# A change to a kernel

A Trainium2 kernel in raw Bass. Each change is traced through the code before it is run; then its result is given, and at the end why.

## The inputs

From the reference program:

~~~python
D_MODEL = 1024
BATCH = 1
SEQ = 1024
DEPTH = 2
DEC_BATCH = 8
DEC_SEQ = 8
PAST_LEN = 8192
PAGE_SIZE = 128
N_AB_LAYERS = (DEPTH + 1) // 2
N_CD_LAYERS = DEPTH // 2
D_A = D_MODEL // 2
CONV_A = 3
N_HEADS_B = 8
NOPE_DIM = 64
ROPE_DIM = 32
V_DIM = 64
Q_RANK = 384
KV_RANK = 256
ROPE_THETA = 10000.0
Q_BLOCK = 128
D_C = D_MODEL // 2
CONV_C = 31
D_D = D_MODEL // 2
G_D = 8
CHUNK = 128
D_FF = ((8 * D_MODEL // 3 + 255) // 256) * 256
D_IN_AB = 3 * D_A + Q_RANK + KV_RANK + ROPE_DIM
D_MIX_AB = D_A + N_HEADS_B * V_DIM
D_IN_CD = 2 * D_C + 2 * D_D
D_MIX_CD = D_C + D_D
EPS = 1e-6
NEG_INF = -1e30
SCALE_B = (NOPE_DIM + ROPE_DIM) ** -0.5
kernel_name = 'hybrid_shortconv_mla_conformer_gmlp_step'
~~~

The reference program's inputs, by name, type and shape:

~~~text
x_prompt: float32 [1, 1024, 1024]
x_sample: float32 [8, 8, 1024]
cache_ckv: float32 [1, 640, 128, 256]
cache_kpe: float32 [1, 640, 128, 32]
state_conv_a: float32 [1, 8, 2, 512]
state_conv_c: float32 [1, 8, 30, 512]
page_table: int32 [8, 64]
c_prompt: float32 [1, 1024]
c_sample: float32 [8, 1024]
w_mod: float32 [2, 1024, 6144]
b_mod: float32 [2, 6144]
norm_mix_pre: float32 [2, 1024]
norm_mix_post: float32 [2, 1024]
norm_ffn_pre: float32 [2, 1024]
norm_ffn_post: float32 [2, 1024]
w_in_ab: float32 [1, 1024, 2208]
conv_a_w: float32 [1, 3, 512]
q_norm: float32 [1, 384]
w_q_up: float32 [1, 384, 768]
kv_norm: float32 [1, 256]
w_kv_up: float32 [1, 256, 1024]
w_out_ab: float32 [1, 1024, 1024]
w_in_cd: float32 [1, 1024, 2048]
conv_c_w: float32 [1, 31, 512]
conv_c_b: float32 [1, 512]
ln_c_g: float32 [1, 512]
ln_c_b: float32 [1, 512]
ln_v_g: float32 [1, 512]
ln_v_b: float32 [1, 512]
w_spatial: float32 [1, 8, 128, 128]
b_spatial: float32 [1, 8, 128]
w_out_cd: float32 [1, 1024, 1024]
w_ffn_gate: float32 [2, 1024, 2816]
w_ffn_up: float32 [2, 1024, 2816]
w_ffn_down: float32 [2, 2816, 1024]
~~~

## The kernel

This version passes the check below. Parts that the changes do not touch are left out, as marked.

~~~python
from contextlib import ExitStack
import numpy as np
import concourse.bass as bass
from concourse import mybir
ALU = mybir.AluOpType
ACT = mybir.ActivationFunctionType
AX = mybir.AxisListType
F32 = mybir.dt.float32
F32R = mybir.dt.float32r
I32 = mybir.dt.int32
ds = bass.ds
P = 128
D = 1024
KD = D // P
NPR = 1024
NB, NT = 8, 8
NSA = NB * NT
T = NPR + NSA
Q = T // 4
DA = 512
KA = DA // P
NH, NOPE, ROPE, VD = 8, 64, 32, 64
QR, KR = 384, 256
QH = NOPE + ROPE
# ... lines 25 to 34 left out
SCALE = float(QH) ** -0.5
NEG = -1e30
G4 = 4
NPAIR = NB // 2
# ... lines 39 to 47 left out
M_SHM, M_SCM, M_GM, M_SHF, M_SCF, M_GF = 0, 8, 16, 24, 32, 40
NM = 48
# ... lines 50 to 127 left out
        ins = pe.matmul(c.ps[32 * q:32 * q + 32, bank, 0:Q], c.ones[:, 0:32], sq[:, q * Q:(q + 1) * Q],
                        start=start, stop=stop, skip_group_check=True)
# ... lines 130 to 132 left out
        ins = pe.matmul(c.ps[:, bank + q, 0:Q], c.first_rows[32 * q:32 * q + 32, :], packed[32 * q:32 * q + 32, :],
                        start=True, stop=True)
# ... lines 135 to 144 left out
        self.computed, self.emptied, self.passed = sems(nc, cm, "computed", "emptied", "passed")
# ... lines 146 to 151 left out
    def hi(self, act, u, turn, n, m=P):
# ... lines 153 to 155 left out
    def lo(self, pool, u, turn, m=P):
# ... lines 157 to 167 left out
    def products(self, pe, u, turn, n, HS, m=P):
# ... lines 169 to 171 left out
def three_pass(pe, ps, bank, w, HS, K, col, m, k0=0, k1=None):
# ... lines 173 to 184 left out
class Units:
    P1 = 4 * KD
    LAST = 48 * (NGRP - 1)
    SEAM = LAST + 4 * KD
    END = SEAM + 48
# ... lines 190 to 213 left out
def stage_tail(c, HS, l, w_out, spill, nxt, out, ring, split, w_ahead):
    nc = c.nc
    Y = c.Y
# ... lines 217 to 221 left out
    with Stage(nc) as cm:
# ... lines 223 to 230 left out
        sg = tile(nc, cm, "sg", [P, T])
# ... lines 232 to 247 left out
        sig_done, gated, hid_hi, hid_lo, y_set, f_squared, f_taken, turned, o_copied = sems(
            nc, cm, "sig_done", "gated", "hid_hi", "hid_lo", "y_set", "f_squared", "f_taken", "turned", "o_copied")
# ... lines 250 to 265 left out
        def bank(n):
            return c.ps[:, n % NB6, 0:Q]
        def qs(q):
            return slice(q * Q, (q + 1) * Q)
# ... lines 270 to 513 left out
        def _(act):
            def to_hi(t, slot, u, turn, done):
                if done is not None:
                    act.wait_ge(computed, done)
                act.wait_ge(w_in[u], 16 * turn + 16)
                act.activation(slots[slot][:, 0, :], raw[u][:, :], ACT.Copy).then_inc(w_hi, 1)
# ... lines 520 to 581 left out
            def scaled_high(q, k):
# ... lines 583 to 586 left out
                t, bias, scale = h_next[k % 4][:, 0:n], c.mod[:, m + shift + k, 0:1], c.mod[:, m + part + k, 0:1]
# ... lines 588 to 672 left out
            with act.Fori(1, NGRP - 1) as i:
                def sigmoids(f):
# ... lines 675 to 732 left out
            def next_high(k):
                layer, part, shift = nxt
                act.wait_ge(h_made, 32 + 24 + k + 1)
                act.activation(HS[:, 0, k, 3 * Q:NPR], h_next[k % 4][:, 0:QP], ACT.Identity,
                               bias=c.mod[:, NM * layer + shift + k, 0:1]).then_inc(h_hi, 1)
# ... lines 738 to 763 left out
        def _(pool):
            def to_lo(t, slot, u):
                pool.wait_ge(w_hi, t + 1)
                pool.tensor_tensor(slots[slot][:, 1, :], raw[u][:, :], slots[slot][:, 0, :].bitcast(F32), ALU.subtract
                                   ).then_inc(w_lo, 1)
# ... lines 769 to 839 left out
        def _(dve):
# ... lines 841 to 879 left out
            def fold(p, q):
                j = 4 * p + q
                dve.wait_ge(x_acc, 4 * j + 3)
                dve.tensor_tensor(x_sum[:, 0:Q], x_sum[:, 0:Q], x_sum[:, Q:2 * Q], ALU.add).then_inc(x_acc, 1)
# ... lines 884 to 1020 left out
            def finish(d, q):
                n = U.close(d, q)
                dve.wait_ge(computed, n + 1)
                dve.tensor_tensor(Y[:, d, qs(q)], Y[:, d, qs(q)], bank(n), ALU.add).then_inc(y_set, 1)
                dve.wait_ge(y_set, 8 * q + d + 1)
                dve.sem_inc(freed_dve, 1)
# ... lines 1027 to 1116 left out
MW = 512
# ... lines 1118 to 1123 left out
        ins = pe.matmul(c.ps[CP * kk:CP * kk + CP, bank, :], c.cpad[:, k0 + kk, :], panel[:, kk, :], start=start, stop=stop,
                        skip_group_check=True)
# ... lines 1126 to 1128 left out
def stage_begin(c, X, spill, x_spilled):
    nc = c.nc
    with Stage(nc) as cm:
# ... lines 1132 to 1144 left out
        square = panel[3][:, 0:D // MW, :].rearrange("p k n -> p (k n)")
# ... lines 1146 to 1175 left out
        def _(sp):
# ... lines 1177 to 1199 left out
        def _(pool):
# ... lines 1201 to 1208 left out
        def _(act):
# ... lines 1210 to 1243 left out
        def _(pe):
# ... lines 1245 to 1299 left out
        def _(dve):
# ... lines 1301 to 1347 left out
FRONT = ([("cq", s) for s in range(3)] + [("ckv", s) for s in range(2)] + [("kpe", 0)]
         + [("gi", 0), ("xa", 0), ("gi", 1), ("xa", 1), ("go", 0), ("gi", 2), ("xa", 2), ("go", 1), ("gi", 3), ("xa", 3),
            ("go", 2), ("go", 3)])
def front_column(t):
    kind, s = FRONT[t]
# ... lines 1353 to 1355 left out
def stage_front(c, HS, ya, cq, ckv, kq, tab, ctok, spill, x_spilled):
# ... lines 1357 to 1360 left out
    NFT = len(FRONT)
    NSL, NBK = 4, 5
    N = 4 * NFT
    NTL = NPR // P + 1
    units = [(t, q) for q in range(4) for t in range(NSL)] + [(t, q) for t in range(NSL, NFT) for q in range(4)]
    at = {u: n for n, u in enumerate(units)}
    by_act = [FRONT[t][0] not in ("xa", "go") for t, q in units]
    freed_count = [sum(b == by_act[n] for b in by_act[:n + 1]) for n in range(N)]
# ... lines 1369 to 1377 left out
    with Stage(nc) as cm:
# ... lines 1379 to 1384 left out
        last_t = tile(nc, cm, "z_last_t", [18, DA])
# ... lines 1386 to 1401 left out
        (p_half, p_copied, p_turned, p_summed, p_set, conv_step, last_set, last_turned, last_out, stored) = sems(
            nc, cm, "p_half", "p_copied", "p_turned", "p_summed", "p_set", "conv_step", "last_set", "last_turned",
            "last_out", "stored")
        block = cm.enter_context(nc.Block())
        def qs(q):
            return slice(q * Q, (q + 1) * Q)
        def bank(n):
            return c.ps[:, n % NBK, 0:Q]
        def wait_free(eng, n):
            eng.wait_ge(freed_act if by_act[n] else freed_dve, freed_count[n])
# ... lines 1412 to 1417 left out
        def _(sp):
# ... lines 1419 to 1461 left out
        def _(pe):
# ... lines 1463 to 1535 left out
        def _(act):
# ... lines 1537 to 1539 left out
            def high(q, k):
                n = Q if q < 3 else QP
                act.wait_ge(h_made, 8 * q + k + 1)
                t, bias, scale = hr[k % 4][:, 0:n], c.mod[:, M_SHM + k, 0:1], c.mod[:, M_SCM + k, 0:1]
                act.activation(HS[:, 0, k, q * Q:q * Q + n], t, ACT.Identity, bias=bias, scale=scale)
                act.activation(t, t, ACT.Identity, bias=bias, scale=scale).then_inc(h_hi, 1)
            def to_hi(t):
                if t >= 4:
                    act.wait_ge(computed, hi_after[t] + 1)
                act.wait_ge(w_in[t % 2], 16 * (t // 2 - 1) + 16)
                act.activation(w[t % NSL][:, 0, :], raw[t % 2][:, :], ACT.Copy).then_inc(w_hi, 1)
            def empty(n):
                t, q = units[n]
                kind, s = FRONT[t]
                act.wait_ge(computed, n + 1)
                if kind in ("cq", "ckv"):
                    width = QR if kind == "cq" else KR
                    if s == 0:
                        dst = ss[kind == "ckv"][:, qs(q)]
                    else:
# ... lines 1560 to 1564 left out
                        dst = sq[m % 2]
                    act.activation(dst, bank(n), ACT.Square, scale=width ** -0.5).then_inc(squared, 1)
                    dst = (cq if kind == "cq" else ckv)[:, s, qs(q)]
# ... lines 1568 to 1586 left out
            def copy_tokens(t):
# ... lines 1588 to 1591 left out
                dst = ct[t % 2][:, :] if t < NTL - 1 else ctok[:, :]
# ... lines 1593 to 1620 left out
        def _(pool):
# ... lines 1622 to 1626 left out
            def to_lo(t):
                pool.wait_ge(w_hi, t - 1)
                pool.tensor_tensor(w[t % NSL][:, 1, :], raw[t % 2][:, :], w[t % NSL][:, 0, :].bitcast(F32), ALU.subtract
                                   ).then_inc(w_lo, 1)
            def add(n):
# ... lines 1632 to 1636 left out
                acc = ss[t == 4][:, qs(q)]
# ... lines 1638 to 1651 left out
        def _(dve):
# ... lines 1653 to 1680 left out
            def invert(j):
                r = ss[j // 4][:, qs(j % 4)]
                dve.wait_ge(rooted, j + 1)
                dve.reciprocal(r, r).then_inc(inverse, 1)
# ... lines 1685 to 1698 left out
            def conv(j):
                step = Link(dve, conv_step, STEPS * j)
                yj = ya[:, j, :]
                def tap(n):
                    m = R_CA + KA * n + j
                    return c.par[:, 1, m:m + 1]
# ... lines 1705 to 1718 left out
            def empty(n):
                t, q = units[n]
                kind, s = FRONT[t]
# ... lines 1722 to 1775 left out
def stage_attention(c, cq, ckv, kq, tab, yb, qlat, qpe):
    nc = c.nc
    NQ = NPR // P
    NU = NH * NQ
    NP2 = NU // 2
    with Stage(nc) as cm:
# ... lines 1782 to 1812 left out
        def _(sp):
# ... lines 1814 to 1820 left out
        def _(pe):
# ... lines 1822 to 1914 left out
        def _(act):
# ... lines 1916 to 1954 left out
        def _(dve):
# ... lines 1956 to 1992 left out
            def invert(u):
                s = st[u % 4]
                dve.wait_ge(exped, u + 1)
                dve.reciprocal(s[:, 3:4], s[:, 2:3]).then_inc(inverted, 1)
# ... lines 1997 to 2007 left out
        def _(pool):
# ... lines 2009 to 2015 left out
            for r in range(4):
                pool.tensor_copy(qpe[32 * r:32 * r + 32, :, :, :],
                                 qa[64:96, :, NPR:T].rearrange("p h (b t) -> p b h t", b=NB)).then_inc(qpe_set, 1)
# ... lines 2019 to 2024 left out
def stage_paged(c, ckv, kq, ctok, qlat, qpe, yb, ring, w_next):
# ... lines 2026 to 2031 left out
    with Stage(nc) as cm:
# ... lines 2033 to 2042 left out
        acc = tile(nc, cm, "acc_all", [P, NPAIR, KR])
# ... lines 2044 to 2050 left out
        w_hi, w_lo = sems(nc, cm, "w_hi", "w_lo")
# ... lines 2052 to 2070 left out
        def _(sp):
# ... lines 2072 to 2074 left out
        def _(pool):
            for g in range(G):
                if g - NPB - 2 in AHEAD:
                    t = AHEAD.index(g - NPB - 2)
                    pool.wait_ge(w_hi, t + 1)
                    pool.tensor_tensor(ring[1][:, t, 1, :], ring[0][t][:, :], ring[1][:, t, 0, :].bitcast(F32), ALU.subtract
                                       ).then_inc(w_lo, 1)
# ... lines 2082 to 2098 left out
        def _(pe):
# ... lines 2100 to 2123 left out
            def scores(g):
# ... lines 2125 to 2137 left out
                for j in range(2):
                    for r in range(2):
                        rows = slice(64 * r, 64 * r + 64)
# ... lines 2141 to 2206 left out
        def _(act):
            def copy_t(g):
# ... lines 2209 to 2214 left out
                act.activation(kT[u][:, :, :].rearrange("p e n -> p (e n)"), KT_, ACT.Copy).then_inc(ct_act, 1)
            def copy_p(g):
# ... lines 2217 to 2220 left out
                act.activation(pt[u][:, :], PT_, ACT.Copy).then_inc(pt_set, 1)
# ... lines 2222 to 2231 left out
            for i in range(NPAIR):
                act.activation(own_p[:, i, :], own[:, i * NSA:(i + 1) * NSA], ACT.Exp, bias=own_b[:, i:i + 1],
                               scale=SCALE, accum_out=ls[:, i:i + 1]).then_inc(own_exped, 1)
            act.wait_ge(own_turned, 1)
            act.activation(own_pt[:, :, :].rearrange("p i r -> p (i r)"), ownT, ACT.Copy).then_inc(own_copied, 1)
            copy_t(0)
            copy_t(1)
            for g in range(G):
# ... lines 2240 to 2243 left out
                if g in AHEAD:
                    t = AHEAD.index(g)
                    act.wait_ge(w_in[t], 16)
                    act.activation(ring[1][:, t, 0, :], ring[0][t][:, :], ACT.Copy).then_inc(w_hi, 1)
        @block.vector
        def _(dve):
# ... lines 2250 to 2255 left out
            def maxes(g):
# ... lines 2257 to 2263 left out
                dve.tensor_scalar(mx[u][:, 1:2], mx[u][:, 0:1], -SCALE, None, ALU.mult).then_inc(biased, 1)
# ... lines 2265 to 2309 left out
                                      c.ps[:, 5 + k, :].rearrange("p (b h t) -> p h b t", b=NB, h=NH))
            ins.then_inc(o_copied, 1)
            dve.wait_ge(y_made, 1)
            for e in range(2):
                dve.tensor_copy(yb[64 * e:64 * e + 64, :, NPR:T],
                                c.ps[64 * e:64 * e + 64, e, 0:4 * NSA].rearrange("p (k t) -> p k t", k=4)
# ... lines 2316 to 2321 stand in the diff
TOKENS = [NTL - 1] + list(range(NTL - 1))
# ... lines 2323 to 2331 stand in the diff
    w_d = c.w_in_cd[0]
# ... lines 2333 to 2373 stand in the diff
    with Stage(nc) as cm:
        vn = tile(nc, cm, "v_tok", [P, NTL, DA])
        wmT = tile(nc, cm, "w_sp_t", [P, GD, P])
        wms = tile(nc, cm, "w_sp_s", [NSA, GD, NSA])
        bias = tile(nc, cm, "b_sp", [P, KA, P])
        zl = tile(nc, cm, "glu_3", [P, T])
        pacc = [tile(nc, cm, f"conv_part{u}", [P, T]) for u in range(2)]
        prod = [tile(nc, cm, f"tap_product{u}", [P, T]) for u in range(2)]
        zs = tile(nc, cm, "glu_hist_s", [P, NB, H0 + NT])
        last = tile(nc, cm, "glu_last", [P, KA, H0 + NSA])
        last_t = tile(nc, cm, "glu_last_t", [H0 + NSA, DA])
        stats = tile(nc, cm, "stats", [P, NTL, 6])
        mv = tile(nc, cm, "mean_var", [P, NTL, 2])
        rstd, nmr = mv[:, :, 1], mv[:, :, 0]
        Y = c.Y
        z = [Y[:, KA + j, :] for j in range(3)] + [zl[:, :]]
        gb = Y[0:NSA, KD - 1, 0:2 * DA].rearrange("p (a d) -> p a d", a=2)
# ... lines 2391 to 2397 stand in the diff
            nc, cm, "w_hi", "w_lo", "computed", "freed_act", "freed_dve", "conv_step", "prod_made", "pool_added", "y_set",
            "zs_set", "last_set", "windowed", "s_reduced", "sp_in", "w_turned", "w_masked", "rep_made", "rep_set",
            "bias_set")
        (v_stats, v_aggr, v_root, v_inv, v_norm, vs_step, stored, v_stored, last_turned, last_out, y_stored, cleared) = sems(
            nc, cm, "v_stats", "v_aggr", "v_root", "v_inv", "v_norm", "vs_step", "stored", "v_stored", "last_turned",
            "last_out", "y_stored", "cleared")
        (ln_added, ln_meant, centred, squared, ln_folded, ln_var, ln_root, ln_inv, ln_scaled, sig_done, shifted, yc_set, c_hi,
         c_lo, d_hi, d_lo) = sems(
# ... lines 2406 to 2408 left out
        def qs(q):
            return slice(q * Q, (q + 1) * Q)
        def four(ap):
            return ap.rearrange("p (k n) -> p k n", k=KA)
        def bank(n):
            return c.ps[:, n % NBK, :]
        def wait_free(eng, n):
            eng.wait_ge(freed_act if by_act[n] else freed_dve, freed_count[n])
        def z_ready(eng, j, q=3):
            eng.wait_ge(freed_dve, freed_count[at["a", j, q]])
# ... lines 2419 to 2433 stand in the diff
                if t >= 2:
                    sp.wait_ge(w_lo, t - 1)
                if t < len(CD_TILES):
                    kind, j = CD_TILES[t]
                    src = w_cols(w_d, CD_COLUMN[kind] + j * P)
                else:
                    src = w_cols(w_next, (t - len(CD_TILES)) * P)
# ... lines 2441 to 2450 left out
            sp.dma_start(c.new_c_s[0, :, 0:H0 - NT, :], c.state_conv_c[0, :, NT:H0, :]).then_inc(stored, 16)
# ... lines 2452 to 2457 left out
            sp.wait_ge(last_out, 1)
            sp.dma_start(c.new_c_p[0, 0], last_t[0:H0, :]).then_inc(stored, 16)
            for b in range(NB):
                sp.dma_start(c.new_c_s[0, b, H0 - NT:H0, :], last_t[H0 + b * NT:H0 + (b + 1) * NT, :]).then_inc(stored, 16)
# ... lines 2462 to 2466 left out
        def _(pe):
            def weights(slot, half, k):
                return wall[:, slot, half, k * P:(k + 1) * P]
            def columns(n):
                kind, j, q = CD_UNITS[n]
                t = CD_TILES.index((kind, j))
                pe.wait_ge(w_lo, t + 1)
# ... lines 2474 to 2477 left out
                ins.then_inc(computed, 1)
            def tokens(n):
                t = CD_UNITS[n][1]
                r = rows[t]
                pe.wait_ge(w_lo, 3 * KA)
# ... lines 2483 to 2487 left out
                ins.then_inc(computed, 1)
            def spatial(n):
                t = CD_UNITS[n][1]
                r = rows[t]
                pe.wait_ge(v_norm, TOKENS.index(t) + 1)
# ... lines 2493 to 2499 left out
                ins.then_inc(computed, 1)
            def turn_spatial(h):
                pe.wait_ge(sp_in, 16 * (GD + 3))
                if h:
                    pe.wait_ge(w_masked, 1)
                for g in range(4):
                    ins = pe.transpose(c.ps[:, 5, g * P:(g + 1) * P], wn[:, 4 * h + g, :], c.ident)
                ins.then_inc(w_turned, 1)
# ... lines 2508 to 2511 left out
            def row_sums():
                pe.wait_ge(rep_set, 1)
                for g in range(GD):
                    e = VD * (g % 2)
                    ins = pe.matmul(c.ps[e:e + VD, 5, (g // 2) * P:(g // 2 + 1) * P], c.ones[:, 0:VD], wmT[:, g, :],
                                    start=True, stop=True)
                ins.then_inc(rep_made, 1)
            def turn_last():
                pe.wait_ge(last_set, KA)
                pe.wait_ge(bias_set, KA)
# ... lines 2522 to 2557 stand in the diff
                        spatial(n)
                    else:
                        columns(n)
        @block.scalar
        def _(act):
            def to_hi(t):
                if t >= 4:
                    act.wait_ge(computed, hi_after[t] + 1)
# ... lines 2566 to 2584 stand in the diff
                    act.wait_ge(windowed, CONVC * j)
                act.activation(zs[:, :, 0:H0], c.stc[:, j, :].rearrange("p (b k) -> p b k", k=H0), ACT.Copy)
                act.activation(zs[:, :, H0:H0 + NT], samples(z[j]), ACT.Copy).then_inc(zs_set, 1)
                act.activation(last[:, j, :], z[j][:, NPR - H0:T], ACT.Copy).then_inc(last_set, 1)
            def window_tap(m):
                j, k = m // CONVC, m % CONVC
                if k == 0:
                    act.wait_ge(zs_set, j + 1)
                    if j >= 1:
                        act.wait_ge(s_reduced, j)
# ... lines 2595 to 2597 left out
            def gate(n):
                _, j, q = CD_UNITS[n]
                act.wait_ge(computed, n + 1)
                act.activation(z[j][:, qs(q)], bank(n)[:, 0:Q], ACT.Sigmoid).then_inc(freed_act, 1)
            def root(i):
# ... lines 2603 to 2605 left out
                act.activation(rstd[0:r, t:t + 1], rstd[0:r, t:t + 1], ACT.Sqrt, bias=c.eps[0:r, 0:1]).then_inc(v_root, 1)
            def normalise(i):
                t = TOKENS[i]
                r = rows[t]
                act.wait_ge(v_inv, 2 * i + 2)
                if t in (0, 1):
                    act.wait_ge(w_turned, 2)
                if 4 <= t < 8:
                    act.wait_ge(s_reduced, KA)
                act.activation(vn[0:r, t, :], bank(NV + i)[0:r], ACT.Identity, bias=nmr[0:r, t:t + 1],
# ... lines 2616 to 2649 stand in the diff
                if n == 2:
                    to_hi(2)
                    to_hi(3)
                for j in range(KA):
                    if n == 8 * j + 8:
                        history(j)
                kind = CD_UNITS[n][0]
                if kind == "g":
                    gate(n)
                for m in range(products_by(n - 1), products_by(n)):
                    product(m)
                    if kind == "v" and m == products_by(n - 1):
                        if n > NV:
                            normalise(n - NV - 1)
                        root(n - NV)
                for m in range(windows_by(n - 1), windows_by(n)):
                    window_tap(m)
# ... lines 2667 to 2696 stand in the diff
            def to_lo(t):
                pool.wait_ge(w_hi, t + 1)
# ... lines 2699 to 2756 stand in the diff
                j, d, h = steps[m]
                if j == 0:
                    z_ready(dve, 0, 2 * h + 1)
                    if d >= 1:
                        dve.wait_ge(conv_step, m)
                else:
                    if d == 0:
# ... lines 2764 to 2770 stand in the diff
                if d == 0:
                    cb = c.par[:, 1, R_CB + j:R_CB + j + 1]
                    ins = dve.tensor_scalar(acc, src, tap(j, d), cb, ALU.mult, ALU.add)
                else:
                    ins = dve.scalar_tensor_tensor(out=acc, in0=src, scalar=tap(j, d), in1=acc, op0=ALU.mult, op1=ALU.add)
# ... lines 2776 to 2784 stand in the diff
                dve.tensor_reduce(y, window, AX.X, ALU.add).then_inc(s_reduced, 1)
            def stat(i):
                t = TOKENS[i]
                r = rows[t]
                dve.wait_ge(computed, NV + i + 1)
                dve.bn_stats(stats[0:r, t, :], bank(NV + i)[0:r]).then_inc(v_stats, 1)
                dve.wait_ge(v_stats, i + 1)
                dve.bn_aggr(mv[0:r, t, :], stats[0:r, t, :]).then_inc(v_aggr, 1)
            def invert(i):
                t = TOKENS[i]
                r = rows[t]
                dve.wait_ge(v_root, i + 1)
                dve.reciprocal(rstd[0:r, t:t + 1], rstd[0:r, t:t + 1]).then_inc(v_inv, 1)
                dve.wait_ge(v_inv, 2 * i + 1)
                dve.tensor_scalar(nmr[0:r, t:t + 1], nmr[0:r, t:t + 1], rstd[0:r, t:t + 1], -1.0, ALU.mult, ALU.mult
                                  ).then_inc(v_inv, 1)
# ... lines 2801 to 2806 left out
            def mask(h):
                dve.wait_ge(w_turned, h + 1)
                for g in range(4):
                    ins = dve.tensor_tensor(wmT[:, 4 * h + g, :], c.ps[:, 5, g * P:(g + 1) * P], c.tril, ALU.mult)
                ins.then_inc(w_masked, 1)
# ... lines 2812 to 2824 left out
            def spatial(n):
                t = CD_UNITS[n][1]
                dve.wait_ge(computed, n + 1)
                if n == NS:
                    dve.wait_ge(y_set, 3)
# ... lines 2830 to 2843 left out
                ins.then_inc(freed_dve, 1)
            def take_a(n):
                _, j, q = CD_UNITS[n]
                dve.wait_ge(computed, n + 1)
                dve.wait_ge(freed_act, freed_count[at["g", j, q]])
                dve.tensor_tensor(z[j][:, qs(q)], bank(n)[:, 0:Q], z[j][:, qs(q)], ALU.mult).then_inc(freed_dve, 1)
            def take_u(n):
                _, s, q = CD_UNITS[n]
# ... lines 2852 to 2891 stand in the diff
                        invert(n - NV - 1)
                    if n == NV + 3:
                        sample_rows()
                    stat(n - NV)
                if n == NS:
# ... lines 2897 to 2909 stand in the diff
                    gated(GATED[n])
                if kind == "u":
                    take_u(n)
                if n in LOW_D:
# ... lines 2914 to 2919 stand in the diff
    spill = nc.dram_tensor("x_spill", (P, KD, T), F32).ap()
    with ExitStack() as cm:
        c.ps = cm.enter_context(nc.psum_tensor("ps", [P, 8, 512], F32))
        c.cst = tile(nc, cm, "cst", [P, NC])
        c.ones = tile(nc, cm, "ones", [P, P])
        c.eps = tile(nc, cm, "eps", [P, 1])
# ... lines 2926 to 2931 left out
        c.Y = tile(nc, cm, "Y", [P, KD, T])
# ... lines 2933 to 2940 left out
        c.fold = c.cst[0:18, C_FOLD:C_FOLD + 9]
# ... lines 2942 to 2945 left out
        with ExitStack() as sc:
# ... lines 2947 to 2949 left out
            with ExitStack() as fr:
# ... lines 2951 to 2957 left out
                HS = tile(nc, fr, "HS_in", [P, 2, KD, T], F32R, side="right")
# ... lines 2959 to 2967 left out
        HS = tile(nc, cm, "HS", [P, 2, KD, T], F32R, side="right")
# ... lines 2969 to 3017 left out
~~~

## The check

Each version is built for the chip and then run in the instruction-level simulator with its race detector on. The run must end, and the outputs must be finite and agree with the reference within bounds. A version can fail by a data race, a semaphore race, a deadlock, NaN or inf, wrong values, a read of memory that it has not written, or a refusal by the build. The simulator fills memory that was never written with NaN and refuses most reads of bytes that still belong to an earlier tile.

## Change 1, to the kernel above

~~~diff
--- before.py
+++ after.py
@@ -2316,6 +2316,7 @@
                                 ).then_inc(y_copied, 1)
 CD_SLOT = (0, 3, 2, 1)
 CD_AHEAD = 5
+CD_ORDER = (2, 3, 0, 1)
 CD_TILES = [(kind, j) for j in range(KA) for kind in ("g", "a")] + [("v", s) for s in CD_SLOT] + [("u", s) for s in CD_SLOT]
 CD_COLUMN = {"a": 0, "g": DA, "u": 2 * DA, "v": 3 * DA}
 NTL = NPR // P + 1
@@ -2323,9 +2324,9 @@
 CD_UNITS = ([(kind, 0, q) for q in range(4) for kind in ("g", "a")]
             + [(kind, j, q) for j in range(1, KA) for kind in ("g", "a") for q in range(4)]
             + [("v", t, 0) for t in TOKENS] + [("s", t, 0) for t in TOKENS]
-            + [("u", s, q) for q in range(4) for s in ((0, 3, 2, 1) if q < 3 else (0, 1, 3, 2))])
+            + [("u", s, q) for q in CD_ORDER for s in ((0, 3, 2, 1) if q != CD_ORDER[3] else (0, 1, 3, 2))])
 CD_AT = {u: n for n, u in enumerate(CD_UNITS)}
-TAPS_P = (8, 10, 13, 16)
+TAPS_P = (10, 12, 12, 13)
 TAPS_V = tuple(CONVC - n for n in TAPS_P)
 def stage_cd(c, HS, ring, w_next):
     nc = c.nc
@@ -2333,41 +2334,54 @@
     H0 = CONVC - 1
     NBK = 5
     N = len(CD_UNITS)
-    NV, NU = CD_AT["v", TOKENS[0], 0], CD_AT["u", 0, 0]
+    NV, NU = CD_AT["v", TOKENS[0], 0], CD_AT["u", 0, CD_ORDER[0]]
     NS = CD_AT["s", TOKENS[0], 0]
     at = CD_AT
     by_act = [u[0] in ("g", "v") for u in CD_UNITS]
     freed_count = [sum(b == by_act[n] for b in by_act[:n + 1]) for n in range(N)]
     HALF = NPR // 2
     steps = [(0, d, h) for h in range(2) for d in range(TAPS_V[0])]
-    steps += [(j, d, h) for j in range(1, KA) for d in range(TAPS_V[j]) for h in range(2)]
-    products = [(j, i) for j in range(KA) for i in range(TAPS_P[j])]
+    steps += [(j, d, h) for j in (1, 2) for d in range(TAPS_V[j]) for h in range(2)]
+    steps += [(3, d, h) for h in (1, 0) for d in range(TAPS_V[3])]
+    products = [(0, i, h) for h in (0, 1) for i in range(TAPS_P[0])]
+    products += [(j, i, None) for j in (1, 2) for i in range(TAPS_P[j])]
+    products += [(3, i, h) for h in (1, 0) for i in range(TAPS_P[3])]
     steps_of = [2 * sum(TAPS_V[:j]) for j in range(KA + 1)]
-    adds_of = [sum(TAPS_P[:j]) - j for j in range(KA + 1)]
+    steps_mid = steps_of[3] + TAPS_V[3]
+    adds_before = [sum(i > 0 for _, i, _ in products[:m]) for m in range(len(products) + 1)]
+    adds_mid = adds_before[len(products) - TAPS_P[3]]
+    adds_all = adds_before[-1]
     raw, wall = ring
     rows = {t: P if t < NTL - 1 else NSA for t in range(NTL)}
     def last_use(t):
         kind, j = CD_TILES[t]
-        return NS - 1 if kind == "v" else at[kind, j, 3]
+        return NS - 1 if kind == "v" else at[kind, j, CD_ORDER[3] if kind == "u" else 3]
     hi_after = {t: last_use(t - 4) for t in range(4, len(CD_TILES) + 1)}
     hi_after[len(CD_TILES) + 1] = last_use(len(CD_TILES) - 1)
     hi_slot = {t: hi_after[t] if t < 12 else NS for t in range(4, len(CD_TILES))}
     def slot(t):
         return CD_SLOT[t % 4] if t < len(CD_TILES) else t - len(CD_TILES)
-    def last_u(q):
-        return NU + KA * q + KA - 1
+    def last_u(i):
+        return NU + KA * i + KA - 1
     def steps_by(n):
         if n < 16:
             return max(0, min(steps_of[1], 4 * (n - 3)))
         if n < NV:
-            return min(steps_of[2], steps_of[1] + 4 * (n - 15)) + max(0, 3 * (n - 25))
-        return min(steps_of[4], steps_of[2] + 18 + 16 * (n - NV + 1) // 3)
+            return steps_of[1] + 59 * (n - 15) // 16
+        return min(steps_of[4], steps_of[1] + 59 + 53 * (n - NV + 1) // 9)
     def products_by(n):
         if n < 16:
-            return max(0, n - 7)
+            return max(0, min(20, 2 * (n - 4)))
         if n < NV:
-            return n - 7
-        return min(len(products), NV - 8 + (24 * (n - NV + 1) + 8) // 9)
+            return 20 + 17 * (n - 15) // 16
+        k = n - NV + 1
+        return 37 + 7 * k // 3 if k <= 3 else min(len(products), 44 + 26 * (k - 3) // 6)
+    def adds_of(j):
+        return adds_before[products.index((j, 0, None if j in (1, 2) else j // 3))]
+    def piece(m):
+        j, i, h = products[m]
+        d = TAPS_V[j] + i
+        return d, HALF if h == 1 else d, HALF if h == 0 else NPR
     def windows_by(n):
         j = min(KA - 1, n // 8 - 1)
         return CONVC * j + min(CONVC, (8 if j == KA - 1 else 6) * (n - 8 * j - 7)) if n >= 8 else 0
@@ -2391,7 +2405,7 @@
         vs = Y[0:NSA, KD - 1, 0:DA]
         wn = vn[:, 0:2, :].rearrange("p t (g s) -> p (t g) s", s=P)
         window = vn[:, 4:8, :].rearrange("p t d -> p (t d)")[:, 0:NSA * CONVC].rearrange("p (b t k) -> p b t k", b=NB, t=NT)
-        ysum = prod[0]
+        ysum = pacc[0]
         w_in = sems(nc, cm, "w_in0", "w_in1")
         (w_hi, w_lo, computed, freed_act, freed_dve, conv_step, prod_made, pool_added, y_set, zs_set, last_set, windowed,
          s_reduced, sp_in, w_turned, w_masked, rep_made, rep_set, bias_set) = sems(
@@ -2419,15 +2433,16 @@
         def tap(j, d):
             m = KA * (H0 - d) + j
             return c.par[:, 2, m:m + 1]
-        MEAN = {NU + 2 + 2 * q: q for q in range(4)}
-        VAR = {NU + 4 + 2 * q: q for q in range(4)}
-        SCALE = {NU + n: q for q, n in enumerate((5, 7, 12, 13))}
-        GATED = {NU + n: q for q, n in enumerate((9, 11, 15))}
-        LOW_D = {NU + n: q for q, n in enumerate((6, 13, 15))}
-        squares = [pacc[0][:, :], pacc[1][:, :], zl[:, :], pacc[0][:, :]]
+        MEAN = {NS: 0, NS + 4: 1, NU + 1: 2, NU + 3: 3}
+        VAR = {NS + 7: 0, NU: 1, NU + 5: 2, NU + 7: 3}
+        CENTRE = {NS: 0, NS + 4: 1, NU + 2: 2, NU + 4: 3}
+        SCALE = {NU + 1: 0, NU + 3: 1, NU + 7: 2, NU + 9: 3}
+        GATED = {NU + 5: 0, NU + 8: 1, NU + 12: 2}
+        LOW_D = {NU + 6: 0, NU + 10: 1, NU + 14: 2}
+        squares = [prod[0][:, :], pacc[1][:, :], zl[:, :], prod[0][:, :]]
         sigmoids = [vn[:, :, :].rearrange("p t d -> p (t d)")[:, q * T:(q + 1) * T] for q in range(4)]
-        END = N + 3
-        TURN_AT = 16
+        TURN = {16: 0, 21: 1}
+        REPEAT_AT, ROW_SUMS_AT, LAST_AT, LAST_OUT_AT = 26, 30, NV + 4, NV + 6
         @block.sync
         def _(sp):
             def load(t):
@@ -2522,36 +2537,63 @@
                 for k in range(KA):
                     ins = pe.transpose(c.ps[0:H0 + NSA, 5, k * P:(k + 1) * P], last[:, k, :], c.ident)
                 ins.then_inc(last_turned, 1)
-            def mean(q):
-                pe.wait_ge(ln_added, q + 3)
-                if q == 0:
+            def token_half(n, half):
+                t = CD_UNITS[n][1]
+                r = rows[t]
+                for k in range(KD):
+                    for i, (a, e) in enumerate(((0, 0), (1, 0), (0, 1))):
+                        ins = pe.matmul(bank(n)[0:r, half * 2 * P:(half + 1) * 2 * P].rearrange("p (s n) -> p s n", s=2),
+                                        HS[:, e, k, t * P:t * P + r], wall[:, 2 * half:2 * half + 2, a, k * P:(k + 1) * P],
+                                        start=(k == 0 and i == 0), stop=(k == KD - 1 and i == 2))
+                return ins
+            def first_tokens():
+                wait_free(pe, NV - NBK)
+                wait_free(pe, NV + 1 - NBK)
+                pe.wait_ge(w_lo, 3 * KA - 1)
+                token_half(NV, 1)
+                token_half(NV + 1, 1)
+                pe.wait_ge(w_lo, 3 * KA)
+                token_half(NV, 0).then_inc(computed, 1)
+                token_half(NV + 1, 0).then_inc(computed, 1)
+            def mean(i):
+                q = CD_ORDER[i]
+                pe.wait_ge(ln_added, 2 if q >= 2 else 4)
+                pe.wait_ge(y_set, 4 if q >= 2 else 5)
+                if q == 3:
+                    pe.wait_ge(s_reduced, KA)
+                if i == 0:
                     pe.wait_ge(last_out, 1)
                 else:
-                    pe.wait_ge(centred, q)
-                pe.matmul(c.ps[:, 5, 0:Q], c.ones[:, :], ysum[:, qs(q)], start=True, stop=True).then_inc(ln_meant, 1)
-            def variance(q):
-                pe.wait_ge(ln_folded, 2 * q + 2)
-                if q >= 2:
-                    pe.wait_ge(ln_root, q - 1)
-                pe.matmul(c.ps[:, 6 + q % 2, 0:Q], c.ones[:, :], squares[q][:, 0:Q], start=True, stop=True).then_inc(ln_var, 1)
+                    pe.wait_ge(centred, i)
+                pe.matmul(c.ps[:, 5, 0:Q], c.ones[:, :], ysum[:, qs(q)], start=True, stop=False)
+                pe.matmul(c.ps[:, 5, 0:Q], c.ones[:, :], Y[:, 3, qs(q)], start=False, stop=True).then_inc(ln_meant, 1)
+            def variance(i):
+                pe.wait_ge(ln_folded, 2 * i + 2)
+                if i < 2:
+                    pe.wait_ge(y_set, 4 + i)
+                else:
+                    pe.wait_ge(ln_root, i - 1)
+                pe.matmul(c.ps[:, 7 - i % 2, 0:Q], c.ones[:, :], squares[i][:, 0:Q], start=True, stop=True).then_inc(ln_var, 1)
             pe.sem_inc(computed, CD_AHEAD)
-            for n in range(CD_AHEAD, END):
-                if n in (TURN_AT, TURN_AT + 3):
-                    turn_spatial((n - TURN_AT) // 3)
-                if n == TURN_AT + 6:
+            for n in range(CD_AHEAD, N):
+                if n in TURN:
+                    turn_spatial(TURN[n])
+                if n == REPEAT_AT:
                     repeat_rows()
-                if n == TURN_AT + 9:
+                if n == ROW_SUMS_AT:
                     row_sums()
-                if n == NS:
+                if n == LAST_AT:
                     turn_last()
                 if n in MEAN:
                     mean(MEAN[n])
                 if n in VAR:
                     variance(VAR[n])
-                if n < N:
+                kind = CD_UNITS[n][0]
+                if n == NV:
+                    first_tokens()
+                elif n != NV + 1:
                     if n >= NBK:
                         wait_free(pe, n - NBK)
-                    kind = CD_UNITS[n][0]
                     if kind == "v":
                         tokens(n)
                     elif kind == "s":
@@ -2566,19 +2608,19 @@
                 act.wait_ge(w_in[t % 2], 16 * (t // 2))
                 act.activation(wall[:, slot(t), 0, :], raw[t % 2][:, :], ACT.Copy).then_inc(w_hi, 1)
             def product(m):
-                j, i = products[m]
-                d = TAPS_V[j] + i
-                z_ready(act, j)
+                j, i, h = products[m]
+                d, lo, hi = piece(m)
+                z_ready(act, j, 1 if j == 0 and h == 0 else 3)
                 if i == 0:
                     if j >= 2:
                         act.wait_ge(y_set, j - 1)
                     dst = pacc[j % 2]
                 else:
-                    a = adds_of[j] + i - 1
+                    a = adds_before[m]
                     if a >= 2:
                         act.wait_ge(pool_added, a - 1)
                     dst = prod[a % 2]
-                act.activation(dst[:, d:NPR], z[j][:, 0:NPR - d], ACT.Copy, scale=tap(j, d)).then_inc(prod_made, 1)
+                act.activation(dst[:, lo:hi], z[j][:, lo - d:hi - d], ACT.Copy, scale=tap(j, d)).then_inc(prod_made, 1)
             def history(j):
                 z_ready(act, j)
                 if j >= 1:
@@ -2616,34 +2658,41 @@
                                scale=rstd[0:r, t:t + 1]).then_inc(v_norm, 1)
                 act.wait_ge(v_norm, i + 1)
                 act.sem_inc(freed_act, 1)
-            def square(q):
-                act.wait_ge(centred, q + 1)
-                if q == 3:
+            def square(i):
+                act.wait_ge(centred, i + 1)
+                if i == 0:
+                    act.wait_ge(pool_added, adds_all)
+                if i == 1:
+                    act.wait_ge(y_set, 5)
+                if i == 3:
                     act.wait_ge(ln_var, 1)
-                act.activation(four(squares[q]), Y[:, 0:KA, qs(q)], ACT.Square).then_inc(squared, 1)
-            def ln_sqrt(q):
-                act.wait_ge(ln_var, q + 1)
-                act.activation(prod[1][:, qs(q)], c.ps[:, 6 + q % 2, 0:Q], ACT.Sqrt, bias=c.eps[:, 0:1], scale=1.0 / DA
+                act.activation(four(squares[i]), Y[:, 0:KA, qs(CD_ORDER[i])], ACT.Square).then_inc(squared, 1)
+            def ln_sqrt(i):
+                act.wait_ge(ln_var, i + 1)
+                act.activation(prod[1][:, qs(i)], c.ps[:, 7 - i % 2, 0:Q], ACT.Sqrt, bias=c.eps[:, 0:1], scale=1.0 / DA
                                ).then_inc(ln_root, 1)
-            def silu(q):
-                act.wait_ge(ln_scaled, q + 1)
+            def silu(i):
+                q = CD_ORDER[i]
+                act.wait_ge(ln_scaled, i + 1)
                 act.wait_ge(computed, NU)
-                sg = four(sigmoids[q])
+                sg = four(sigmoids[i])
                 for k in range(KA):
                     g, b = c.par[:, 1, R_LG + k:R_LG + k + 1], c.par[:, 1, R_LB + k:R_LB + k + 1]
                     act.activation(sg[:, k, :], Y[:, k, qs(q)], ACT.Sigmoid, bias=b, scale=g).then_inc(sig_done, 1)
                 for k in range(KA):
                     g, b = c.par[:, 1, R_LG + k:R_LG + k + 1], c.par[:, 1, R_LB + k:R_LB + k + 1]
                     if k == 0:
-                        act.wait_ge(sig_done, KA * q + KA)
+                        act.wait_ge(sig_done, KA * i + KA)
                     act.activation(Y[:, k, qs(q)], Y[:, k, qs(q)], ACT.Identity, bias=b, scale=g).then_inc(shifted, 1)
-            def high_d(q):
-                act.wait_ge(computed, last_u(q) + 1)
-                act.wait_ge(freed_dve, freed_count[last_u(q)])
+            def high_d(i):
+                q = CD_ORDER[i]
+                act.wait_ge(computed, last_u(i) + 1)
+                act.wait_ge(freed_dve, freed_count[last_u(i)])
                 act.activation(HS[:, 0, KA:KD, qs(q)], Y[:, KA:KD, qs(q)], ACT.Copy).then_inc(d_hi, 1)
-            def high_c(q):
-                act.wait_ge(computed, last_u(q) + 1)
-                act.wait_ge(yc_set, q + 1)
+            def high_c(i):
+                q = CD_ORDER[i]
+                act.wait_ge(computed, last_u(i) + 1)
+                act.wait_ge(yc_set, i + 1)
                 act.activation(HS[:, 0, 0:KA, qs(q)], Y[:, 0:KA, qs(q)], ACT.Copy).then_inc(c_hi, 1)
             act.sem_inc(w_hi, 2)
             for n in range(NU):
@@ -2667,30 +2716,33 @@
                 if n == NS:
                     to_hi(12)
                     normalise(NTL - 1)
-                for t in range(4, len(CD_TILES)):
-                    if hi_slot[t] == n and t != 12:
+                for t in range(4, 12):
+                    if hi_slot[t] == n:
                         to_hi(t)
+            to_hi(13)
             square(0)
+            square(1)
+            to_hi(14)
+            to_hi(15)
             ln_sqrt(0)
-            square(1)
+            ln_sqrt(1)
+            silu(0)
+            square(2)
             high_d(0)
-            ln_sqrt(1)
-            square(2)
-            silu(0)
+            silu(1)
             square(3)
-            silu(1)
+            high_c(0)
             ln_sqrt(2)
             ln_sqrt(3)
             high_d(1)
-            high_c(0)
+            high_c(1)
+            silu(2)
             high_d(2)
-            silu(2)
             to_hi(len(CD_TILES))
-            high_c(1)
             silu(3)
+            high_c(2)
             to_hi(len(CD_TILES) + 1)
             high_d(3)
-            high_c(2)
             high_c(3)
         @block.gpsimd
         def _(pool):
@@ -2699,58 +2751,62 @@
                 pool.tensor_tensor(wall[:, slot(t), 1, :], raw[t % 2][:, :], wall[:, slot(t), 0, :].bitcast(F32), ALU.subtract
                                    ).then_inc(w_lo, 1)
             def add(m):
-                j, i = products[m]
+                j, i, _ = products[m]
                 if i == 0:
                     return
-                d, a = TAPS_V[j] + i, adds_of[j] + i - 1
+                _, lo, hi = piece(m)
+                a = adds_before[m]
                 pool.wait_ge(prod_made, m + 1)
                 if a >= 1:
                     pool.wait_ge(pool_added, a)
-                acc = pacc[j % 2][:, d:NPR]
-                pool.tensor_tensor(acc, acc, prod[a % 2][:, d:NPR], ALU.add).then_inc(pool_added, 1)
+                acc = pacc[j % 2][:, lo:hi]
+                pool.tensor_tensor(acc, acc, prod[a % 2][:, lo:hi], ALU.add).then_inc(pool_added, 1)
             def fold(q):
                 pool.wait_ge(squared, q + 1)
                 s = squares[q]
                 pool.tensor_tensor(s[:, 0:2 * Q], s[:, 0:2 * Q], s[:, 2 * Q:4 * Q], ALU.add).then_inc(ln_folded, 1)
                 pool.wait_ge(ln_folded, 2 * q + 1)
                 pool.tensor_tensor(s[:, 0:Q], s[:, 0:Q], s[:, Q:2 * Q], ALU.add).then_inc(ln_folded, 1)
-            def low_c(q):
-                pool.wait_ge(c_hi, q + 1)
+            def low_c(i):
+                q = CD_ORDER[i]
+                pool.wait_ge(c_hi, i + 1)
                 pool.tensor_tensor(HS[:, 1, 0:KA, qs(q)], Y[:, 0:KA, qs(q)], HS[:, 0, 0:KA, qs(q)].bitcast(F32), ALU.subtract
                                    ).then_inc(c_lo, 1)
             for u in range(2):
                 pool.memset(pacc[u][:, 0:TAPS_V[u]], 0.0).then_inc(cleared, 1)
-            def sum_three():
-                pool.wait_ge(pool_added, adds_of[KA])
-                pool.wait_ge(s_reduced, KA)
-                pool.wait_ge(y_set, 2)
-                pool.tensor_tensor(ysum[:, :], Y[:, 0, :], Y[:, 1, :], ALU.add).then_inc(ln_added, 1)
-                pool.wait_ge(ln_added, 1)
+            def sum_three(h):
+                e = slice(HALF, T) if h else slice(0, HALF)
                 pool.wait_ge(y_set, 3)
-                pool.tensor_tensor(ysum[:, :], ysum[:, :], Y[:, 2, :], ALU.add).then_inc(ln_added, 1)
+                pool.wait_ge(s_reduced, 3)
+                pool.tensor_tensor(ysum[:, e], Y[:, 0, e], Y[:, 1, e], ALU.add).then_inc(ln_added, 1)
+                pool.wait_ge(ln_added, 1 if h else 3)
+                pool.tensor_tensor(ysum[:, e], ysum[:, e], Y[:, 2, e], ALU.add).then_inc(ln_added, 1)
             pool.sem_inc(w_lo, 2)
             to_lo(2)
-            to_lo(3)
-            for n in range(NU):
+            for n in range(NS):
                 for m in range(products_by(n - 1), products_by(n)):
                     add(m)
-                for t in range(4, len(CD_TILES)):
+                if n == 9:
+                    to_lo(3)
+                for t in range(4, 12):
                     if hi_slot[t] == n:
                         to_lo(t)
-                        if t == 13:
-                            sum_three()
-            pool.wait_ge(ln_added, 2)
-            pool.wait_ge(y_set, 4)
-            for q in range(4):
-                pool.tensor_tensor(ysum[:, qs(q)], ysum[:, qs(q)], Y[:, 3, qs(q)], ALU.add).then_inc(ln_added, 1)
-            for q in range(4):
-                fold(q)
+                if n == NV + 5:
+                    sum_three(1)
+            sum_three(0)
+            to_lo(12)
+            to_lo(13)
+            fold(0)
+            fold(1)
+            to_lo(14)
+            to_lo(15)
+            fold(2)
+            fold(3)
             low_c(0)
             low_c(1)
             to_lo(len(CD_TILES))
             to_lo(len(CD_TILES) + 1)
             low_c(2)
-            low_c(3)
         @block.vector
         def _(dve):
             def step(m):
@@ -2764,7 +2820,7 @@
                         z_ready(dve, j)
                         dve.wait_ge(y_set, j)
                     else:
-                        dve.wait_ge(conv_step, m - 1)
+                        dve.wait_ge(conv_step, m if j == 3 else m - 1)
                 o0 = d if h == 0 else 0
                 acc = c.ps[:, 6 + h, o0:HALF]
                 src = z[j][:, h * HALF + o0 - d:(h + 1) * HALF - d]
@@ -2776,9 +2832,14 @@
                 ins.then_inc(conv_step, 1)
             def finish(j):
                 dve.wait_ge(conv_step, steps_of[j + 1])
-                dve.wait_ge(pool_added, adds_of[j + 1])
+                dve.wait_ge(pool_added, adds_of(j + 1))
                 dve.tensor_tensor(Y[:, j, 0:NPR].rearrange("p (h n) -> p h n", h=2), c.ps[:, 6:8, :],
                                   pacc[j % 2][:, 0:NPR].rearrange("p (h n) -> p h n", h=2), ALU.add).then_inc(y_set, 1)
+            def finish_half(h):
+                e = slice(h * HALF, (h + 1) * HALF)
+                dve.wait_ge(conv_step, steps_mid if h else steps_of[4])
+                dve.wait_ge(pool_added, adds_mid if h else adds_all)
+                dve.tensor_tensor(Y[:, 3, e], c.ps[:, 6 + h, :], pacc[1][:, e], ALU.add).then_inc(y_set, 1)
             def reduce(j):
                 dve.wait_ge(windowed, CONVC * j + CONVC)
                 y = samples(Y[:, j, :])
@@ -2852,40 +2913,51 @@
                 dve.wait_ge(computed, n + 1)
                 dve.wait_ge(freed_dve, freed_count[NU - 1])
                 dve.tensor_tensor(Y[:, KA + s, qs(q)], bank(n)[:, 0:Q], Y[:, KA + s, qs(q)], ALU.mult).then_inc(freed_dve, 1)
-            def centre(q):
-                dve.wait_ge(ln_meant, q + 1)
+            def centre(i):
+                q = CD_ORDER[i]
+                dve.wait_ge(ln_meant, i + 1)
                 m = c.ps[:, 5, 0:Q].unsqueeze(1).broadcast_to([P, KA, Q])
                 dve.scalar_tensor_tensor(out=Y[:, 0:KA, qs(q)], in0=m, scalar=-1.0 / DA, in1=Y[:, 0:KA, qs(q)],
                                          op0=ALU.mult, op1=ALU.add).then_inc(centred, 1)
-            def scale(q):
-                r = prod[1][:, qs(q)]
-                dve.wait_ge(ln_root, q + 1)
+            def scale(i):
+                q = CD_ORDER[i]
+                r = prod[1][:, qs(i)]
+                dve.wait_ge(ln_root, i + 1)
                 dve.reciprocal(r, r).then_inc(ln_inv, 1)
-                dve.wait_ge(ln_inv, q + 1)
-                dve.wait_ge(squared, q + 1)
+                dve.wait_ge(ln_inv, i + 1)
+                dve.wait_ge(squared, i + 1)
                 dve.tensor_tensor(Y[:, 0:KA, qs(q)], Y[:, 0:KA, qs(q)], r.unsqueeze(1).broadcast_to([P, KA, Q]), ALU.mult
                                   ).then_inc(ln_scaled, 1)
-            def gated(q):
-                dve.wait_ge(shifted, KA * q + KA)
-                dve.tensor_tensor(Y[:, 0:KA, qs(q)], Y[:, 0:KA, qs(q)], four(sigmoids[q]), ALU.mult).then_inc(yc_set, 1)
-            def low_d(q):
-                dve.wait_ge(d_hi, q + 1)
+            def gated(i):
+                q = CD_ORDER[i]
+                dve.wait_ge(shifted, KA * i + KA)
+                dve.tensor_tensor(Y[:, 0:KA, qs(q)], Y[:, 0:KA, qs(q)], four(sigmoids[i]), ALU.mult).then_inc(yc_set, 1)
+            def low_d(i):
+                q = CD_ORDER[i]
+                dve.wait_ge(d_hi, i + 1)
                 dve.tensor_tensor(HS[:, 1, KA:KD, qs(q)], Y[:, KA:KD, qs(q)], HS[:, 0, KA:KD, qs(q)].bitcast(F32), ALU.subtract
                                   ).then_inc(d_lo, 1)
+            def low_c(i):
+                q = CD_ORDER[i]
+                dve.wait_ge(c_hi, i + 1)
+                dve.tensor_tensor(HS[:, 1, 0:KA, qs(q)], Y[:, 0:KA, qs(q)], HS[:, 0, 0:KA, qs(q)].bitcast(F32), ALU.subtract
+                                  ).then_inc(d_lo, 1)
             for n in range(N):
-                if n in (TURN_AT, TURN_AT + 3):
-                    mask((n - TURN_AT) // 3)
-                if n == TURN_AT + 6:
+                if n in TURN:
+                    mask(TURN[n])
+                if n == REPEAT_AT:
                     set_rows()
-                if n == TURN_AT + 9:
+                if n == ROW_SUMS_AT:
                     row_bias()
                 for j in range(KA):
-                    if n == 8 * j + (14 if j < KA - 1 else 13):
+                    if n == (8 * j + 14 if j < KA - 1 else NV + 4):
                         reduce(j)
                 for m in range(steps_by(n - 1), steps_by(n)):
                     step(m)
-                    if m + 1 in steps_of:
+                    if m + 1 in steps_of[1:4]:
                         finish(steps_of.index(m + 1) - 1)
+                    if m + 1 == steps_mid:
+                        finish_half(1)
                 kind = CD_UNITS[n][0]
                 if kind == "v":
                     if n > NV:
@@ -2897,13 +2969,15 @@
                     invert(NTL - 1)
                 if kind == "a":
                     take_a(n)
+                if n == LAST_OUT_AT:
+                    dve.wait_ge(last_turned, 1)
+                    dve.tensor_copy(last_t[:, :], c.ps[0:H0 + NSA, 5, 0:DA]).then_inc(last_out, 1)
+                if n in CENTRE:
+                    centre(CENTRE[n])
                 if kind == "s":
                     spatial(n)
-                if n == NU - 1:
-                    dve.wait_ge(last_turned, 1)
-                    dve.tensor_copy(last_t[:, :], c.ps[0:H0 + NSA, 5, 0:DA]).then_inc(last_out, 1)
-                if n in MEAN:
-                    centre(MEAN[n])
+                if n == NS + 6:
+                    finish_half(0)
                 if n in SCALE:
                     scale(SCALE[n])
                 if n in GATED:
@@ -2914,6 +2988,7 @@
                     low_d(LOW_D[n])
             gated(3)
             low_d(3)
+            low_c(3)
 def build(nc, a, o):
     c = Core(nc, a, o)
     c.n_phys = a["cache_ckv"].shape[1]
~~~

### Trace

1. Hunks in order.
   - Constants: `CD_ORDER` makes the u units run q = 2, 3, 0, 1. `TAPS_P` becomes (10, 12, 12, 13), so `TAPS_V` is (21, 19, 19, 18).
   - Schedules: `steps`, `products`, `steps_by`, `products_by`, `adds_before` and `piece` change. Tile 0 and tile 3 of the convolution are split in halves.
   - Buffers: `ysum` moves from `prod[0]` to `pacc[0]`, and `squares` uses `prod[0]`, `pacc[1]` and `zl`. The event tables `MEAN`, `VAR`, `CENTRE` and the rest move.
   - PE: `token_half` and `first_tokens` appear, `mean` becomes two accumulating matmuls in bank 5, and `variance` uses banks 7 and 6.
   - ACT: `product` by pieces, `square`/`ln_sqrt`/`silu`/`high_*` indexed by i, and a new tail order with `to_hi(13..15)`.
   - Pool: `add` by pieces, `sum_three(h)`, `to_lo(3)` moved from before the loop to `if n == 9`, the loop ends at NS, and `low_c(3)` goes to DVE.
   - DVE: step waits for j = 3, `finish_half`, moved `reduce`, `centre` and `last_out`, and `low_c(3)`.

2. Numbers. KA = 4, NTL = 9, Q = 272, T = 1088. The g and a units are 0..31, so NV = 32, NS = 41, NU = 50, N = 66. Units 0..7 are g,a interleaved by q, so `at["g",0,3]` = 6 and `at["a",0,3]` = 7. Then g1 is 8..11 and a1 is 12..15.

3. DVE steps. `steps_of` = [0, 42, 80, 118, 154] and `steps_mid` = 136. `steps_by(14)` = 42, `steps_by(31)` = 101, `steps_by(40)` = 154. Tile 1 starts at n = 16, after `take_a(15)`. Tile 2 starts at n = 26, after unit 23. Tile 3 starts at n = 35, after unit 31. For j = 1, 2 the accumulator was last written at m-2, and `conv_step >= m-1` covers it. For j = 3 it was m-1, and `m if j == 3` covers that.

4. Are uncleared columns of `pacc` read? The memset zeroes 21 columns of `pacc[0]` and 19 of `pacc[1]`. Tile 2 writes from 19 and tile 3 from 18, so columns below stay zero. Half 0 of tile 0 reads z up to 512-21 = 491, inside quarters 0 and 1 (544 columns), which `z_ready(act, 0, 1)` names. No fault here.

5. Does `finish(0)` at n = 14 starve? It needs `adds_of(1)` = 18. `products_by(14)` = 20, and by then ACT has only waited on computed values up to 12. PE reaches them with frees of units up to 6. It ends.

6. `ysum = pacc[0]`: `sum_three` waits `y_set` 3, and `finish(2)` is the last reader of that buffer. `ln_added` runs 1, 2 for half 1 and 3, 4 for half 0. `mean` waits 2 for q >= 2 (columns from 544) and 4 for q = 0, 1, where q = 1 straddles 512. Ordered.

7. `first_tokens`: two groups run in turn in one bank. The Trainium skill's PSUM page says the first matmul of a group clears the written bits of the bank, not its data. Half 1 is already complete when half 0 starts, so its sums survive.

8. `variance(0)` writes bank 7 after `y_set` 4, and `variance(1)` writes bank 6 after `y_set` 5. Those are the `finish_half` reads of banks 7 and 6. Closed.

9. Weight tiles on Pool. The before-loop lines are now `pool.sem_inc(w_lo, 2)` and `to_lo(2)`, giving `w_lo` = 3. Which tile comes next? `hi_after[4]` = `last_use(0)` = 6, `hi_after[5]` = 7, `hi_after[6]` = 11. `hi_slot` equals these for t < 12. The loop therefore issues `to_lo(4)` at n = 6, `to_lo(5)` at n = 7, and only at n = 9 `to_lo(3)`. The `w_lo` values are 3 (tile 2), 4 (tile 4), 5 (tile 5), 6 (tile 3).

10. Who relies on the count? PE `columns(n)` has `pe.wait_ge(w_lo, t + 1)`. Tile 3 (a, 1) is used from unit 12 with a wait for 4. That value is now met by tile 4. PE then reads `wall[:, 1, 1, :]` (slot(3) = `CD_SLOT[3]` = 1) while Pool's `to_lo(3)` is still to write it.

11. Does another wait order that write before unit 12? PE also does `wait_free(pe, 7)`, which is DVE's `take_a(7)`. That hangs on `computed` and `freed_act`, neither of which follows `to_lo(3)`. Units 8..11 wait only for `w_lo` 3 and for frees of 3..6. TURN comes at 16. Nothing orders the pair. `to_lo(3)` also sits behind ten products and the load of tile 5, so it is late.

12. The raw buffer too: `load(5)` waits `w_lo >= t - 1` = 4, met by `to_lo(4)`, and overwrites `raw[1]`, which held tile 3. `to_lo(5)` waits `w_hi` 6, and `to_hi(5)` waits `w_in[1]` at 32, so the overwrite is complete before `to_lo(3)` reads `raw[1]`. The low half of tile 3 becomes tile 5's raw minus tile 3's high. That is an ordered but wrong value, which would spoil any use of it. Is there a deadlock? `load(7)` waits for 6, which `to_lo(3)` gives at n = 9, and PE waits only for 4, so progress continues.

13. Remaining places. ACT's tail issues `to_hi(13)` before `square(0)`, and Pool issues `to_lo(12)`, `to_lo(13)`, `fold(0)`, matching. `low_c(3)` on DVE increments `d_lo` in place of `c_lo`. No printed wait names either count, so nothing is concluded there.

14. Weighing. The PE read of slot 1's low half against Pool's write has no ordering on any schedule and arises at unit 12. The wrong low weights show up only at the output comparison. Stale or unwritten bytes in that slot are possible, but what it held before is in left-out lines. The forecast is a data race over `wall` between `columns(12)` and `to_lo(3)`.

Verdict before the run: it fails with a data race (chance of passing: 4 in 100).

### Result

The version failed with a data race.

~~~text
RaceCondition: Single-core race (core 0)
WRITE(w_ring_6563) without proper synchronization with prior op READ(w_ring_6563) which is PE instruction #13475, but this WRITE is only synchronized with PE instructions through #13400.
Prior Instruction I-18828 :  PE Matmult out=[dt.float32@ps_set+1536:[[4096, 128], [1, 272]]] in=[dt.float32r@HS_12814_set+272:[[17408, 128], [1, 272]], dt.float32r@w_ring_6563_set+3072:[[8192, 128], [1, 128]]] start_tensor_calc=False stop_tensor_calc=False tile_size=(128, 128) tile_position=(0, 0) 
Current Instruction I-20789 :  PL TensorTensor wait:S[w_hi_18505]>=4 out=[dt.float32r@w_ring_6563_set+3072:[[8192, 128], [1, 1024]]] in=[dt.float32@w_raw1_60_set:[[1024, 128], [1, 1024]], dt.float32@w_ring_6563_set+2048:[[8192, 128], [1, 1024]]] op=AluOpType.subtract  update:S[w_lo_18506]++1
~~~

## Trying a fix

Steps 9 to 11 found it. Write I-20789 is `to_lo(3)`: `w_hi` >= 4, `w_raw1`, offset 3072 = slot 1, low half. Read I-18828 has HS offset 272 (q = 1) and PSUM offset 1536 (bank 3): unit 13 of tile 3. PE #13475 is that read; the write is ordered only through #13400.

~~~diff
--- before.py
+++ after.py
@@ -2784,9 +2784,8 @@
             pool.sem_inc(w_lo, 2)
             to_lo(2)
+            to_lo(3)
             for n in range(NS):
                 for m in range(products_by(n - 1), products_by(n)):
                     add(m)
-                if n == 9:
-                    to_lo(3)
                 for t in range(4, 12):
                     if hi_slot[t] == n:
~~~

With `to_lo(3)` before the loop, `w_lo` reaches 4 only after tile 3's low half is written, and tiles 4 and 5 give 5 and 6, so `columns(12)` and `load(5)` count the right tile. Its wait for `w_hi` 4 is met by ACT at n = 2, before any product, so no cycle arises. Every other part of the change stays. The risk is a second fault in the halves, layer norm or tail that this early race hid. Chance of passing: 88 in 100.

The patched version deadlocked.

~~~text
DeadlockException: Deadlock detected!
simulate(): machine quiescent with 10 timeline(s) still parked — deadlock:
  Core 0: DVE waits for PL, PL waits for ACT, ACT waits for DVE.
  The program has branches, so an instruction said to be still to come may never run.
  Core 0: DVE is stuck at I-21391 (TensorTensor, kernel.py:2835): pool_added_18512 (Sem110) is 38 and must be >= 40. PL I-20891 (TensorTensor, kernel.py:2763) would add 1, but comes 1 instruction after I-20890, where PL is stuck; 25 more instructions would add to it.
  Core 0: PL is stuck at I-20890 (EventSemaphore, just before kernel.py:2763): prod_made_18511 (Sem109) is 42 and must be >= 43. ACT I-20504 (Activation, kernel.py:2623) would add 1, but comes 5 instructions after I-20496, where ACT is stuck; 27 more instructions would add to it.
[cut]
~~~

### A second try, on top of the first

The weight race is gone; this deadlock was hidden behind it. DVE's `pool_added` >= 40 is `finish(2)`, which needs products up to 43. `steps_by(34)` = 101 + 159 // 9 = 118 puts it before DVE's `invert(1)` and `stat(2)`. `products_by(33)` = 41, so ACT issues product 41 (`prod_made` 42, 38 adds), then `normalise(1)`, whose `v_inv` 4 comes from `invert(1)`; product 42, which Pool awaits as `prod_made` 43, is behind it. That closes the circle. The new `steps_by` and `products_by` set it off. `finish_half(1)` repeats it at n = 37: step 136 falls there and needs product 56, but ACT issues only product 52 before `normalise(4)`, which needs `invert(4)`. Both finishes must come one unit later. Subtracting 8 in `steps_by` gives 117 at n = 34 and 135 at n = 37, curing both and leaving the product schedule alone.

~~~diff
--- before.py
+++ after.py
@@ -2369,5 +2369,5 @@
         if n < NV:
             return steps_of[1] + 59 * (n - 15) // 16
-        return min(steps_of[4], steps_of[1] + 59 + 53 * (n - NV + 1) // 9)
+        return min(steps_of[4], steps_of[1] + 59 + (53 * (n - NV + 1) - 8) // 9)
     def products_by(n):
         if n < 16:
~~~

`finish(2)` now falls at n = 35 and `finish_half(1)` at n = 38, after the inversions and statistics that ACT needs to issue products 43 and 56. Step 153 slips to n = 41, still before `finish_half(0)` at NS + 6 = 47, and it touches only bank 6 and `zl`. `sum_three(1)` and `mean(0)` still get `y_set` 3 and 4 in time. The remaining risk is an unseen fault in the reordered layer norm or tail. Chance of passing: 84 in 100.

The patched version passed the check.

The pass confirms that both faults are gone; it was not run on a chip. The patch cures: `w_lo` now counts the tiles in index order, and both finishes stand after the `invert` and `stat` that ACT needs for their products. It gives up Pool's first adds ahead of `to_lo(3)` and runs `finish(2)` and `finish_half(1)` a unit later. No run tested the n = 37 circle alone. "Both finishes must come one unit later" is false: after `stat` in the same unit would do. "touches only bank 6 and `zl`" omits the tap from `c.par`.

## Why change 1 failed

The rule for the race comes from the code: where readers wait for `w_lo` at `t + 1`, that count stands for tile t only if the issue order is the index order. The kernel before the change had `to_lo(3)` ahead of its loop, so Pool finished tiles in index order.

The second rule follows from the engines' in-order queues: work that a wait needs must not stand, on another queue, behind a wait for something later on the waiter's own queue. `steps_by` and `products_by` are tuned apart, yet `finish` joins them, and `normalise` and `root` sit after the first product of a v unit. So in the v units the products that a finish needs must be issued by that first product, or the finish must follow `invert` and `stat`.

Before the change the schedules left that room. `finish(2)` fell at n = 35 and needed the first 31 products, while `products_by(34)` was 24 + 80 // 9 = 32.

A chip could be harmed by the race too: no other printed wait orders the read, so the matmul can take the slot's old bytes (not run).

The trace in hindsight. The forecast was right, and steps 9 to 11 decided it. The reported read is in unit 13, one after `columns(12)`.

The trace missed the second fault, which the run of the first try showed once the race was gone. Step 5 tested only `finish(0)` for starvation; the same test on `finish(2)` and `finish_half(1)`, with ACT's waits inside the v units, would have found it. The patched version lacks it. Step 13 rested partly on left-out lines.

To carry over. When a call that increments a counting semaphore moves inside a loop, list the new issue order against the counts that consumers read as "item t is done". Then check each moved wait for work that its producer can issue only after a later call on the same queue as the wait.
